# Front section rework: the first 2048 adaLN modulation columns move to a column-tiled TensorE product, and the xa projection is split by sequence half

A Trainium2 kernel in raw Bass, reviewed for correctness before it was run.

## The reference

~~~python
import jax, jax.numpy as jnp
from jax import lax
import numpy as np
D_MODEL = 1024
BATCH = 1
SEQ = 1024
DEPTH = 1
D_MIX = D_MODEL
D_LRU = D_MIX // 2
D_SGU = D_MIX - D_LRU
LRU_HEADS = 8
LRU_HEAD_DIM = D_LRU // LRU_HEADS
CONV_WIDTH = 4
LRU_C = 8.0
SGU_HEADS = 8
SGU_HEAD_DIM = D_SGU // SGU_HEADS
CHUNK = 128
N_EXPERTS = 32
TOP_K = 4
D_EXPERT = D_MODEL
SWIGLU_ALPHA = 1.702
SWIGLU_LIMIT = 7.0
EXPERT_BLOCK = 128
EPS = 1e-6
kernel_name = 'hymba_style_rglru_sgu_moe_adaln_layer'
def rmsnorm(x, g):
    xf = x.astype(jnp.float32)
    y = xf * lax.rsqrt(jnp.mean(xf * xf, axis=-1, keepdims=True) + EPS)
    return (y * g.astype(jnp.float32)).astype(x.dtype)
def layernorm(x, g, b):
    xf = x.astype(jnp.float32)
    mu = jnp.mean(xf, axis=-1, keepdims=True)
    var = jnp.mean(jnp.square(xf - mu), axis=-1, keepdims=True)
    y = (xf - mu) * lax.rsqrt(var + EPS)
    return (y * g.astype(jnp.float32) + b.astype(jnp.float32)).astype(x.dtype)
def rg_lru_group(xa, ya, conv_w, conv_b, wr, br, wi, bi, lam):
    bsz, s, ch = xa.shape
    xc = lax.conv_general_dilated(
        xa, conv_w[:, None, :].astype(xa.dtype), window_strides=(1,),
        padding=[(CONV_WIDTH - 1, 0)], dimension_numbers=('NWC', 'WIO', 'NWC'),
        feature_group_count=ch) + conv_b.astype(xa.dtype)
    xh = xc.reshape(bsz, s, LRU_HEADS, LRU_HEAD_DIM)
    rec = jnp.einsum('bshi,hio->bsho', xh, wr.astype(xa.dtype)).reshape(bsz, s, ch)
    inp = jnp.einsum('bshi,hio->bsho', xh, wi.astype(xa.dtype)).reshape(bsz, s, ch)
    r_gate = jax.nn.sigmoid(rec.astype(jnp.float32) + br.astype(jnp.float32))
    i_gate = jax.nn.sigmoid(inp.astype(jnp.float32) + bi.astype(jnp.float32))
    log_a = -LRU_C * r_gate * jax.nn.softplus(-lam.astype(jnp.float32))
    a = jnp.exp(log_a)
    mult = jnp.sqrt(-jnp.expm1(2.0 * log_a))
    bterm = mult * i_gate * xc.astype(jnp.float32)
    def combine(left, right):
        a1, b1 = left
        a2, b2 = right
        return a1 * a2, a2 * b1 + b2
    _, h = lax.associative_scan(combine, (a, bterm), axis=1)
    return (h * ya.astype(jnp.float32)).astype(xa.dtype)
def sgu_group(u, v, ln_g, ln_b, w_s, b_s):
    bsz, s, ch = v.shape
    v = layernorm(v, ln_g, ln_b)
    vh = v.reshape(bsz, s // CHUNK, CHUNK, SGU_HEADS, SGU_HEAD_DIM)
    causal = jnp.tril(jnp.ones((CHUNK, CHUNK), dtype=bool))
    wm = jnp.where(causal[None], w_s, 0.0).astype(v.dtype)
    mixed = jnp.einsum('hts,bnshe->bnthe', wm, vh) + b_s.T.astype(v.dtype)[None, None, :, :, None]
    return u * mixed.reshape(bsz, s, ch)
def moe(h, router_w, router_b, w_gu, b_gu, w_down, b_down):
    bsz, s, d = h.shape
    n_tok = bsz * s
    hf = h.reshape(n_tok, d)
    logits = (hf @ router_w).astype(jnp.float32) + router_b.astype(jnp.float32)
    top_logit, top_e = lax.top_k(logits, TOP_K)
    gates = jax.nn.softmax(top_logit, axis=-1)
    n_assign = n_tok * TOP_K
    flat_e = top_e.reshape(n_assign).astype(jnp.int32)
    order = jnp.argsort(flat_e)
    sorted_e = flat_e[order]
    sorted_tok = (order // TOP_K).astype(jnp.int32)
    sorted_gate = gates.reshape(n_assign)[order]
    counts = jnp.bincount(flat_e, length=N_EXPERTS).astype(jnp.int32)
    padded = (counts + EXPERT_BLOCK - 1) // EXPERT_BLOCK * EXPERT_BLOCK
    pad_end = jnp.cumsum(padded)
    pad_start = pad_end - padded
    grp_start = jnp.cumsum(counts) - counts
    dest = pad_start[sorted_e] + jnp.arange(n_assign, dtype=jnp.int32) - grp_start[sorted_e]
    n_rows = n_assign + N_EXPERTS * EXPERT_BLOCK
    n_blocks = n_rows // EXPERT_BLOCK
    row_tok = jnp.full((n_rows,), n_tok, jnp.int32).at[dest].set(sorted_tok)
    row_gate = jnp.zeros((n_rows,), jnp.float32).at[dest].set(sorted_gate)
    block_start = jnp.arange(n_blocks, dtype=jnp.int32) * EXPERT_BLOCK
    block_e = jnp.minimum(jnp.searchsorted(pad_end, block_start, side='right'), N_EXPERTS - 1)
    hf_pad = jnp.concatenate([hf, jnp.zeros((1, d), hf.dtype)], axis=0)
    xs = hf_pad[row_tok].reshape(n_blocks, EXPERT_BLOCK, d)
    def expert_block(args):
        xb, e = args
        gu = xb @ w_gu[e] + b_gu[e]
        g, lin = jnp.split(gu, 2, axis=-1)
        g = jnp.minimum(g, SWIGLU_LIMIT)
        lin = jnp.clip(lin, -SWIGLU_LIMIT, SWIGLU_LIMIT)
        act = g * jax.nn.sigmoid(SWIGLU_ALPHA * g) * (lin + 1.0)
        return act @ w_down[e] + b_down[e]
    ys = lax.map(expert_block, (xs, block_e)).reshape(n_rows, d)
    ys = ys.astype(jnp.float32) * row_gate[:, None]
    out = jnp.zeros((n_tok + 1, d), jnp.float32).at[row_tok].add(ys)[:n_tok]
    return out.reshape(bsz, s, d).astype(h.dtype)
def setup_inputs(seed: int = 0) -> dict:
    key = jax.random.key(seed)
    ks = jax.random.split(key, 32)
    f32 = jnp.float32
    L = DEPTH
    def nrm(k, shape, scale):
        return jax.random.normal(k, shape, f32) * scale
    def gain(k, shape):
        return 1.0 + 0.1 * jax.random.normal(k, shape, f32)
    a0 = jax.random.uniform(ks[12], (L, D_LRU), f32, 0.9, 0.999)
    a_base = a0 ** (1.0 / LRU_C)
    lru_lambda = jnp.log(a_base) - jnp.log1p(-a_base)
    return {
        'x': nrm(ks[0], (BATCH, SEQ, D_MODEL), 1.0),
        'c': nrm(ks[1], (BATCH, D_MODEL), 1.0),
        'ada_w': nrm(ks[2], (L, D_MODEL, 6 * D_MODEL), 0.5 * D_MODEL ** -0.5),
        'ada_b': nrm(ks[3], (L, 6 * D_MODEL), 0.02),
        'norm1_g': gain(ks[4], (L, D_MODEL)),
        'w_in': nrm(ks[5], (L, D_MODEL, 2 * D_MIX), D_MODEL ** -0.5),
        'conv_w': nrm(ks[6], (L, CONV_WIDTH, D_LRU), CONV_WIDTH ** -0.5),
        'conv_b': nrm(ks[7], (L, D_LRU), 0.02),
        'lru_wr': nrm(ks[8], (L, LRU_HEADS, LRU_HEAD_DIM, LRU_HEAD_DIM), LRU_HEAD_DIM ** -0.5),
        'lru_br': nrm(ks[9], (L, D_LRU), 0.1),
        'lru_wi': nrm(ks[10], (L, LRU_HEADS, LRU_HEAD_DIM, LRU_HEAD_DIM), LRU_HEAD_DIM ** -0.5),
        'lru_bi': nrm(ks[11], (L, D_LRU), 0.1),
        'lru_lambda': lru_lambda,
        'sgu_ln_g': gain(ks[13], (L, D_SGU)),
        'sgu_ln_b': nrm(ks[14], (L, D_SGU), 0.02),
        'sgu_w': nrm(ks[15], (L, SGU_HEADS, CHUNK, CHUNK), 0.5 * CHUNK ** -0.5),
        'sgu_b': 1.0 + nrm(ks[16], (L, SGU_HEADS, CHUNK), 0.1),
        'gnorm_lru_g': gain(ks[17], (L, D_LRU)),
        'gnorm_sgu_g': gain(ks[18], (L, D_SGU)),
        'w_out': nrm(ks[19], (L, D_MIX, D_MODEL), D_MIX ** -0.5),
        'norm2_g': gain(ks[20], (L, D_MODEL)),
        'router_w': nrm(ks[21], (L, D_MODEL, N_EXPERTS), D_MODEL ** -0.5),
        'router_b': nrm(ks[22], (L, N_EXPERTS), 0.01),
        'exp_w_gu': nrm(ks[23], (L, N_EXPERTS, D_MODEL, 2 * D_EXPERT), D_MODEL ** -0.5),
        'exp_b_gu': nrm(ks[24], (L, N_EXPERTS, 2 * D_EXPERT), 0.02),
        'exp_w_down': nrm(ks[25], (L, N_EXPERTS, D_EXPERT, D_MODEL), D_EXPERT ** -0.5),
        'exp_b_down': nrm(ks[26], (L, N_EXPERTS, D_MODEL), 0.02),
        'final_g': gain(ks[27], (D_MODEL,)),
    }
def reference(x, c, ada_w, ada_b, norm1_g, w_in, conv_w, conv_b, lru_wr, lru_br, lru_wi, lru_bi,
              lru_lambda, sgu_ln_g, sgu_ln_b, sgu_w, sgu_b, gnorm_lru_g, gnorm_sgu_g, w_out,
              norm2_g, router_w, router_b, exp_w_gu, exp_b_gu, exp_w_down, exp_b_down, final_g):
    c_act = jax.nn.silu(c)
    h = x
    for l in range(DEPTH):
        mod = c_act @ ada_w[l] + ada_b[l]
        sh1, sc1, g1, sh2, sc2, g2 = jnp.split(mod[:, None, :], 6, axis=-1)
        z = rmsnorm(h, norm1_g[l]) * (1.0 + sc1) + sh1
        proj = z @ w_in[l]
        xa, ya, u, v = jnp.split(proj, [D_LRU, 2 * D_LRU, 2 * D_LRU + D_SGU], axis=-1)
        o_lru = rg_lru_group(xa, jax.nn.gelu(ya), conv_w[l], conv_b[l], lru_wr[l], lru_br[l],
                             lru_wi[l], lru_bi[l], lru_lambda[l])
        o_sgu = sgu_group(jax.nn.gelu(u), jax.nn.gelu(v), sgu_ln_g[l], sgu_ln_b[l], sgu_w[l], sgu_b[l])
        heads = jnp.concatenate([rmsnorm(o_lru, gnorm_lru_g[l]), rmsnorm(o_sgu, gnorm_sgu_g[l])], axis=-1)
        h = h + g1 * (heads @ w_out[l])
        z2 = rmsnorm(h, norm2_g[l]) * (1.0 + sc2) + sh2
        h = h + g2 * moe(z2, router_w[l], router_b[l], exp_w_gu[l], exp_b_gu[l], exp_w_down[l], exp_b_down[l])
    return rmsnorm(h, final_g)
_drawn_inputs = setup_inputs
def setup_inputs(seed=0):
    import zlib
    import numpy as np
    out = dict(_drawn_inputs(seed))
    spreads = {}
    factors = {'conv_b': 2.976,
     'lru_br': 7.272,
     'lru_bi': 4.824,
     'sgu_ln_g': 5.187,
     'sgu_ln_b': 50.203,
     'router_b': 4.954,
     'exp_b_gu': 8.0,
     'exp_b_down': 8.0,
     'sgu_b': 3.448}
    for name, (base, spread) in spreads.items():
        noise = np.random.default_rng([zlib.crc32(name.encode()), seed]).standard_normal(out[name].shape)
        drawn = base * np.exp(spread * noise) if base else spread * noise
        out[name] = __import__('jax').numpy.asarray(drawn.astype(out[name].dtype))
    for name, factor in factors.items():
        out[name] = (out[name] * factor).astype(out[name].dtype)
    return out
~~~

## The kernel before

This version passed the check below.

Parts that the change does not touch are left out, as marked.

~~~python
from contextlib import ExitStack
import concourse.bass as bass
from concourse import mybir
F32 = mybir.dt.float32
BF16 = mybir.dt.bfloat16
I32 = mybir.dt.int32
ACT = mybir.ActivationFunctionType
ALU = mybir.AluOpType
AX = mybir.AxisListType
P = 128
D = 1024
S = 1024
KT = D // P
TT = S // P
BANK = 512
DL = 512
CT = DL // P
NE = 32
TOPK = 4
SLOTS = 128
NB = S // SLOTS
UNIT = 32
UMAX = SLOTS // UNIT
MAX_ITEMS = NE + S * TOPK // SLOTS
MAX_UNITS = NE + S * TOPK // UNIT
ROUND = float(2 ** 23)
EPS = 1e-6
ALPHA = 1.702
LIMIT = 7.0
NEG = -3.0e38
TRASH = SLOTS
SEMW = 16
PARAM_ROWS = [("c", 8), ("norm1_g", 8), ("norm2_g", 8), ("conv_b", 4), ("lru_br", 4), ("lru_bi", 4),
              ("lru_lambda", 4), ("gnorm_lru_g", 4), ("gnorm_sgu_g", 4), ("conv_w", 16), ("ada_b", 48)]
ROW = {}
# ... lines 36 to 39 left out
NROWS = _n
SH1, SC1, G1, SH2, SC2, G2 = (8 * i for i in range(6))
DENSE = [("ada", 0), ("ada", 1), ("ada", 2), ("ada", 3), ("win", 0), ("ada", 4), ("ada", 5), ("win", 1),
         ("ada", 6), ("ada", 7), ("win", 2), ("ada", 8), ("ada", 9), ("win", 3), ("ada", 10), ("ada", 11),
         ("wout", 0), ("wout", 1)]
DENSE_AT = {key: n for n, key in enumerate(DENSE)}
DENSE_SLOTS = 4
CHUNKS = 12
SLOT_OF_PAIR = (2, 3, 4, 0, 1, 5)
IT_E, IT_B, IT_UNITS, IT_BEFORE = range(4)
CUM_ITEMS, CUM_UNITS = 4 * P, 4 * P + NE
BIAS = 768
def bank_jobs():
    jobs = [("cols", 0, "dve")]
    jobs += [("mod", j, "dve") for j in range(4)]
    jobs += [("zT", (k, th), "dve" if k % 2 else "act") for th in range(2) for k in range(KT)]
    jobs += [("xa", (m, th), "dve") for m in range(CT) for th in range(2)]
    jobs += [("mod", j, "dve") for j in (4, 5)]
    jobs += [("g1row", q, "dve") for q in range(2)]
    jobs += [("wm", q, "dve") for q in range(2)]
    def gates(ct):
        return [(g, (ct, th), "act") for g in ("rec", "inp") for th in range(2)]
    for ct in range(CT):
        jobs += [("ya", (ct, th), "act") for th in range(2)]
        if ct >= 1:
            jobs += gates(ct - 1)
        if ct == 2:
            jobs += [("mod", 6, "dve")]
    for m in range(CT):
        jobs += [("u", (m, th), "act") for th in range(2)]
# ... lines 70 to 94 left out
JOBS = bank_jobs()
JOB = {(name, i): n for n, (name, i, _) in enumerate(JOBS)}
BANKS = 8
def drained_before(n, who):
    return sum(j[2] == who for j in JOBS[:n + 1])
def drained_by(n):
    who = JOBS[n][2]
    return who, sum(j[2] == who for j in JOBS[:n + 1])
def build(nc, ins, out):
# ... lines 104 to 107 left out
    hs_rows = nc.dram_tensor("hs_rows", (S + TRASH, D), F32, kind="Internal").ap()
    acc_rows = nc.dram_tensor("acc_rows", (S + TRASH, D), F32, kind="Internal").ap()
    with ExitStack() as ctx:
        def sb(name, shape, dt=F32):
            return ctx.enter_context(nc.sbuf_tensor(name, shape, dt))
        def sem(name):
            return ctx.enter_context(nc.semaphore(name))
        big = sb("big", [P, 6, 4096])
        r1 = sb("r1", [P, 8192])
        r2 = sb("r2", [P, 16384])
        psum = ctx.enter_context(nc.psum_tensor("psum", [P, BANKS, BANK], F32))
        def ring(key):
            return big[:, DENSE_AT[key] % DENSE_SLOTS, :].rearrange("p (k n) -> p k n", k=8)
        lru_t = big[:, 4, :].rearrange("p (i n) -> p i n", i=4)
        s5 = big[:, 5, :]
        ln_g = s5[:, 0:512]
        ln_b = s5[:, 512:1024]
        sgu_bias = s5[:, 1024:1536].rearrange("p (h t) -> p h t", h=4)
        wmT = s5[:, 1536:2560].rearrange("p (h t) -> p h t", h=8)
        wr_bd = s5[:, 2560:3072].rearrange("p (c n) -> p c n", c=CT)
        wi_bd = s5[:, 3072:3584].rearrange("p (c n) -> p c n", c=CT)
        router_w = s5[:, 3584:3840].rearrange("p (k e) -> p k e", k=KT)
        zT = r1[:, :].rearrange("p (k n) -> p k n", k=KT)
        h_rows = r1[:, :].rearrange("p (t n) -> p t n", t=TT)
        xaT = r2[:, 0:4096].rearrange("p (c n) -> p c n", c=CT)
        v_rows = r2[:, 4096:8192].rearrange("p (t n) -> p t n", t=TT)
        yaT = r2[:, 8192:12288].rearrange("p (c n) -> p c n", c=CT)
# ... lines 135 to 163 left out
        rsum = rt[:, 1408:1416]
        before_b = consts_b[:, 0:P]
        ones_b = consts_b[:, P:2 * P]
        sel_b = consts_b[:, 2 * P:2 * P + TT * NE].rearrange("p (t e) -> p t e", t=TT)
        gtmp = rt[:, 1416:1672].rearrange("p (t e) -> p t e", t=TT)
        items_i = rt[0:1, 0:CUM_UNITS + NE].bitcast(I32)
        ex4 = rt[:, 1672:1704].rearrange("p (t i) -> p t i", t=TT)
        ident = sb("ident", [P, P])
        ones = sb("ones", [P, P])
        before = lru_t[:, 0, 0:P]
        prow = r2[:, 0:P]
        cols = sb("cols", [P, NROWS])
        cact = sb("cact", [P, KT])
        mod = sb("mod", [P, 48])
        scale1 = sb("scale1", [P, KT])
        scale2 = sb("scale2", [P, KT])
        gacc = sb("gacc", [P, 2, 512])
        g1row = sb("g1row", [P, D])
        zero = sb("zero", [P, 256])
        ssum = sb("ssum", [P, TT])
        srt = sb("srt", [P, TT])
        rstd = sb("rstd", [P, TT])
        eps = sb("eps", [P, 1])
        tiny = sb("tiny", [P, 1])
        sp = sb("sp", [P, 8, CT])
# ... lines 189 to 306 left out
        def wait_drained(eng, n):
            who, count = drained_by(n)
            eng.wait_ge(act_drained if who == "act" else dve_drained, count)
        LAST_ACT = sum(j[2] == "act" for j in JOBS)
        LAST_DVE = sum(j[2] == "dve" for j in JOBS)
# ... lines 312 to 322 left out
        def chunk_source(e, q):
            if q < 8:
                return w_gu[e, q * P:(q + 1) * P, :]
            return w_down[e, (q - 8) * 256:(q - 7) * 256, :].rearrange("(k p) n -> p k n", p=P)
        block = ctx.enter_context(nc.Block())
        @block.sync
        def _(sp_):
            for name, rows in PARAM_ROWS:
                src = ins[name]
                pat = {2: "a (r p) -> (a r) p", 3: "a w (r p) -> (a w r) p"}[len(src.shape)]
                sp_.dma_start(prow[ROW[name]:ROW[name] + rows, :], src.rearrange(pat, p=P)).then_inc(param_in, SEMW)
            for n, (kind, j) in enumerate(DENSE):
                if n == DENSE_SLOTS:
                    for t in range(TT):
                        sp_.dma_start(x_rows[:, t, :], x[t * P:(t + 1) * P, :]).then_inc(x_in[t], SEMW)
                if n >= DENSE_SLOTS:
                    old, i = DENSE[n - DENSE_SLOTS]
                    if old == "ada":
                        sp_.wait_ge(gemv_made, i + 1)
                    else:
                        last = ("v", TT - 1) if i == 3 else (("xa", "ya", "u")[i], (CT - 1, 1))
                        sp_.wait_ge(filled, JOB[last] + 1)
                w = {"ada": ada_w, "win": w_in, "wout": w_out}[kind]
                sp_.dma_start(ring((kind, j)), w[:, j * 512:(j + 1) * 512].rearrange("(k p) n -> p k n", p=P)
                              ).then_inc(dense_in[n % DENSE_SLOTS], SEMW)
            sp_.wait_ge(filled, JOB[("v", TT - 1)] + 1)
            for t in range(TT):
                sp_.dma_start(h_rows[:, t, :], x[t * P:(t + 1) * P, :]).then_inc(xr_in[t], SEMW)
            def bias_in_rows(e):
                at = (e % 2) * BIAS
                for j in range(4):
                    rows = bias_rows[32 * j:32 * j + 32, at:at + BIAS]
                    sp_.dma_start(rows[:, 0:512].rearrange("p (a n) -> p a n", a=2),
                                  ins["exp_b_gu"][0, e:e + 1, :].rearrange("o (a n) -> o a n", a=2)
                                  [:, :, 256 * j:256 * j + 256].broadcast_to([UNIT, 2, 256])).then_inc(bias_in, SEMW)
                    sp_.dma_start(rows[:, 512:768],
                                  ins["exp_b_down"][0, e:e + 1, 256 * j:256 * j + 256].broadcast_to([UNIT, 256])
                                  ).then_inc(bias_in, SEMW)
            for q in range(CHUNKS):
                if q == 0:
                    sp_.wait_ge(gemv_made, 12)
                if q == 4:
                    sp_.wait_ge(filled, JOB[("ssq", (1, 1))] + 1)
# ... lines 366 to 392 left out
                sp_.dma_start(h_rows[:, t, :], acc_rows[t * P:(t + 1) * P, :]).then_inc(fin_in[t], SEMW)
            for t in range(TT):
                sp_.wait_ge(fin_made, t + 1)
                sp_.dma_start(out_rows[t * P:(t + 1) * P, :], h_rows[:, t, :]).then_inc(stored, SEMW)
            sp_.wait_ge(stored, SEMW * TT)
        @block.gpsimd
        def _(pool):
            chain = [0]
            def link(ins_):
                chain[0] += 1
                ins_.then_inc(pool_chain, 1)
                pool.wait_ge(pool_chain, chain[0])
            link(pool.memset(ident[:, :], 0.0))
            link(pool.affine_select(out=ident[:, :], in_=ident[:, :], compare_op=ALU.not_equal, fill=1.0, base=0,
                                    pattern=[[-1, P]], channel_multiplier=1))
            link(pool.memset(ones[:, :], 1.0))
            link(pool.memset(before[:, :], 1.0))
            link(pool.affine_select(out=before[:, :], in_=before[:, :], compare_op=ALU.is_gt, fill=0.0, base=0,
                                    pattern=[[1, P]], channel_multiplier=-1))
            link(pool.tensor_copy(before_b, before[:, :]))
            link(pool.tensor_copy(ones_b, ones[:, :]))
            link(pool.memset(eps[:, :], EPS))
            link(pool.memset(tiny[:, :], 1e-30))
            link(pool.memset(s5[:, 2560:3584], 0.0))
            link(pool.iota(iota_e[:, :], pattern=[[1, NE]], base=0, channel_multiplier=0,
# ... lines 418 to 431 left out
            pool.memset(zero[:, :], 0.0).then_inc(const_made, 1)
            pool.wait_ge(gemv_made, 3)
            pool.dma_start(wm_raw, ins["sgu_w"][0].rearrange("h t s -> t h s")).then_inc(wm_in, SEMW)
            for s in range(2):
# ... lines 436 to 446 left out
            for rows in (hs_rows, acc_rows):
                pool.dma_start(rows[S:S + P, :].rearrange("p (a n) -> p a n", a=4),
                               zero[:, :].unsqueeze(1).broadcast_to([P, 4, 256])).then_inc(hs_out, SEMW)
            pool.wait_ge(dve_drained, drained_by(JOB[("wm", 1)])[1])
            pool.affine_select(out=wmT, in_=wmT, compare_op=ALU.is_ge, fill=0.0, base=0,
                               pattern=[[0, 8], [1, P]], channel_multiplier=-1).then_inc(wm_masked, 1)
# ... lines 453 to 467 left out
            pool.tensor_tensor(gacc[:, :, :].rearrange("p q (i n) -> p (q i) n", i=4),
                               ident[:, :].unsqueeze(1).broadcast_to([P, 8, P]),
                               mod[:, G2:G2 + 8].unsqueeze(2).broadcast_to([P, 8, P]), ALU.mult).then_inc(g2_diag_made, 1)
            pool.wait_ge(filled, JOB[("lg", 0)] + 1)
            link(pool.iota(iota_s, pattern=[[1, S]], base=1, channel_multiplier=0,
# ... lines 473 to 529 left out
        def _(act):
            chain = [0]
            def link(ins_):
                chain[0] += 1
                ins_.then_inc(act_chain, 1)
                act.wait_ge(act_chain, chain[0])
            def take(name, i):
                n = JOB[(name, i)]
                act.wait_ge(filled, n + 1)
                return bank_of(n)
            act.wait_ge(const_made, 1)
            act.wait_ge(dve_drained, 1)
            act.activation(cact[:, :], cols[:, ROW["c"]:ROW["c"] + 8], ACT.Silu).then_inc(cact_made, 1)
            for t in range(TT):
                act.wait_ge(x_in[t], SEMW)
                link(act.activation(r1[:, 0:D], x_rows[:, t, :], ACT.Square, accum_out=ssum[:, t:t + 1]))
                act.activation(srt[:, t:t + 1], ssum[:, t:t + 1], ACT.Sqrt, bias=eps[:, 0:1], scale=1.0 / D
                               ).then_inc(sqrt_made, 1)
            act.wait_ge(affine_made, 1)
            for th in range(2):
                for k in range(0, KT, 2):
                    b = take("zT", (k, th))
                    act.activation(zT[:, k, th * 512:(th + 1) * 512], b, ACT.Identity, bias=mod[:, SH1 + k:SH1 + k + 1],
                                   scale=scale1[:, k:k + 1]).then_inc(act_drained, 1)
            act.wait_ge(sp_exp, 1)
            act.activation(sp[:, 2, :], sp[:, 1, :], ACT.Exp, scale=-1.0).then_inc(sp_exp, 1)
            def gelu(name, i, dst):
                b = take(name, i)
                act.activation(dst, b, ACT.Gelu_apprx_tanh).then_inc(act_drained, 1)
            def gates(ct):
                if ct == 0:
# ... lines 561 to 563 left out
                for g, bias, i in (("rec", "lru_br", 1), ("inp", "lru_bi", 2)):
                    for th in range(2):
                        b = take(g, (ct, th))
                        ins_ = act.activation(lru_t[:, i, th * 512:(th + 1) * 512], b, ACT.Sigmoid,
                                              bias=cols[:, ROW[bias] + ct:ROW[bias] + ct + 1])
                        ins_.then_inc(act_drained, 1)
                act.wait_ge(act_drained, drained_by(JOB[("inp", (ct, 1))])[1])
                link(act.activation(lru_t[:, 3, :], lru_t[:, 1, :], ACT.Exp, scale=sp[:, 7, ct:ct + 1]))
                act.activation(lru_t[:, 1, :], lru_t[:, 1, :], ACT.Tanh, scale=sp[:, 6, ct:ct + 1]).then_inc(decay_made, 1)
                act.wait_ge(mult2_made, ct + 1)
                act.activation(lru_t[:, 0, :], lru_t[:, 0, :], ACT.Sqrt, bias=tiny[:, 0:1]).then_inc(mult_made, 1)
            def group_squares(grp, th):
                act.wait_ge(sgu_made if grp else lru_made, 4 * th + 4 if grp else CT)
                src = uT if grp else yaT
                act.activation(lru_t[:, :, th * 512:(th + 1) * 512], src[:, :, th * 512:(th + 1) * 512], ACT.Square
                               ).then_inc(squares, 1)
            def group_root(grp, th):
                b = take("ssq", (grp, th))
                act.activation(xaT[:, 2 * grp + th, 0:512], b, ACT.Sqrt, bias=eps[:, 0:1], scale=1.0 / DL
                               ).then_inc(act_drained, 1)
            for ct in range(CT):
                for th in range(2):
# ... lines 586 to 626 left out
            for th in range(2):
                for t in range(4 * th, 4 * th + 4):
                    norm_h(t)
                for k in range(0, KT, 2):
# ... lines 631 to 633 left out
                    act.activation(z2T[:, k, :], b, ACT.Identity, bias=mod[:, SH2 + k:SH2 + k + 1],
                                   scale=scale2[:, k:k + 1]).then_inc(act_drained, 1)
                b = take("lgT", th)
                if th == 0:
                    act.wait_ge(mixpar_in, SEMW * 10)
                act.activation(lgT_sb[:, th * 512:(th + 1) * 512], b[0:NE, :], ACT.Identity, bias=rbias[:, 0:1]
                               ).then_inc(act_drained, 1)
            act.wait_ge(top_made, 1)
            act.activation(ex4, ex4, ACT.Exp).then_inc(exp_made, 1)
            act.activation(gate, gate, ACT.Exp).then_inc(exp_made, 1)
            def modulate(turn, half):
                act.wait_ge((z1_made, z2_made)[half], turn + 1)
                for i in range(4):
# ... lines 647 to 701 left out
        def _(pe):
            def open_bank(name, i):
                n = JOB[(name, i)]
                if n >= BANKS:
                    wait_drained(pe, n - BANKS)
                return bank_of(n)
            def dense_ready(key):
                n = DENSE_AT[key]
                pe.wait_ge(dense_in[n % DENSE_SLOTS], SEMW * (n // DENSE_SLOTS + 1))
            def mod_cols(j):
                b = open_bank("mod", j)
                pe.wait_ge(gemv_made, j + 1)
                for i in range(4):
                    last = pe.matmul(b[:, i:i + 1], gacc[:, j % 2, i * P:(i + 1) * P], ones[:, 0:1],
                                     start=(i == 0), stop=True, skip_group_check=True)
                last.then_inc(filled, 1)
            def gate_row(name, q):
                b = open_bank(name, q)
                pe.wait_ge(diag_made, q + 1)
                pe.matmul(b, ones[:, :], gacc[:, q, :], start=True, stop=True).then_inc(filled, 1)
            def project(name, key, m, th):
                b = open_bank(name, (m, th))
                w = ring(key)
                for k in range(KT):
                    last = pe.matmul(b, w[:, k, m * P:(m + 1) * P], zT[:, k, th * 512:(th + 1) * 512],
                                     start=(k == 0), stop=(k == KT - 1))
                last.then_inc(filled, 1)
            pe.wait_ge(param_in, SEMW * len(PARAM_ROWS))
            pe.wait_ge(const_made, 1)
            b = open_bank("cols", 0)
            pe.transpose(b[:, 0:NROWS], prow[0:NROWS, :], ident[0:NROWS, 0:NROWS]).then_inc(filled, 1)
            for j in range(4):
                mod_cols(j)
            for th in range(2):
                pe.wait_ge(x_scaled, 4 * th + 4)
                for k in range(KT):
                    b = open_bank("zT", (k, th))
                    for i in range(4):
                        last = pe.transpose(b[:, i * P:(i + 1) * P], x_rows[:, 4 * th + i, k * P:(k + 1) * P], ident[:, :])
                    last.then_inc(filled, 1)
            dense_ready(("win", 0))
            for who, drained in (("act", act_drained), ("dve", dve_drained)):
                pe.wait_ge(drained, drained_before(JOB[("zT", (KT - 1, 1))], who))
            for m in range(CT):
                for th in range(2):
                    project("xa", ("win", 0), m, th)
            for j in (4, 5):
                mod_cols(j)
            for q in range(2):
                gate_row("g1row", q)
            pe.wait_ge(wm_in, SEMW)
            for q in range(2):
                b = open_bank("wm", q)
                for i in range(4):
                    last = pe.transpose(b[:, i * P:(i + 1) * P], wm_raw[:, 4 * q + i, :], ident[:, :])
                last.then_inc(filled, 1)
            def gates(ct):
# ... lines 759 to 764 left out
            def sum_squares(grp, th):
                b = open_bank("ssq", (grp, th))
                if (grp, th) == (1, 0):
# ... lines 768 to 772 left out
                    return
                pe.wait_ge(squares_summed, 3 if grp else th + 1)
                pe.matmul(b, ones[:, :], xaT[:, 2 * grp + th, 512:1024], start=True, stop=True).then_inc(filled, 1)
            dense_ready(("win", 1))
            pe.wait_ge(mixpar_in, SEMW * 10)
# ... lines 778 to 853 left out
            b = open_bank("lg", 0)
            pe.wait_ge(act_drained, drained_by(JOB[("lgT", 1)])[1])
            for t in range(TT):
                last = pe.transpose(b[:, t * NE:(t + 1) * NE], lgT_sb[:, t * P:(t + 1) * P], ident[0:NE, 0:NE])
# ... lines 858 to 879 left out
            last.then_inc(filled, 1)
            pe.wait_ge(act_drained, LAST_ACT)
            pe.wait_ge(dve_drained, LAST_DVE)
            def make_list(turn):
                pe.wait_ge(hot_made, turn + 1)
# ... lines 885 to 920 left out
            def wait_unit(sem_, n):
                pe.reg_add(level, before_, n)
                pe.wait_ge(sem_, level)
            def gate_and_linear(u, half, release=None):
                for k in range(4 * half, 4 * half + 4):
                    if u == 0:
# ... lines 927 to 936 left out
            def transpose_act(u):
# ... lines 938 to 940 left out
                last.then_inc(at_made, 1)
            def down(u, first, last_f, release=None):
                for f in range(first, last_f):
                    if f == 0:
# ... lines 945 to 1023 left out
        def _(dve):
            chain = [0]
            def link(ins_):
                chain[0] += 1
                ins_.then_inc(dve_chain, 1)
                dve.wait_ge(dve_chain, chain[0])
            def take(name, i):
                n = JOB[(name, i)]
                dve.wait_ge(filled, n + 1)
                return bank_of(n)
            def col(name, i=0, n=1):
                return cols[:, ROW[name] + i:ROW[name] + i + n]
            b = take("cols", 0)
            dve.tensor_copy(cols[:, :], b[:, 0:NROWS]).then_inc(dve_drained, 1)
            dve.wait_ge(dve_drained, 1)
            link(dve.tensor_scalar(sp[:, 0, :], col("lru_lambda", 0, 4), -1.0, None, ALU.mult))
            dve.tensor_tensor(sp[:, 1, :], col("lru_lambda", 0, 4), sp[:, 0, :], ALU.max).then_inc(sp_exp, 1)
            def mod_products(j):
                n = DENSE_AT[("ada", j)]
                dve.wait_ge(dense_in[n % DENSE_SLOTS], SEMW * (n // DENSE_SLOTS + 1))
                if j >= 2:
                    dve.wait_ge(filled, JOB[("mod", j - 2)] + 1)
                w, a = ring(("ada", j)), gacc[:, j % 2, :]
                link(dve.tensor_scalar(a, w[:, 0, :], cact[:, 0:1], None, ALU.mult))
                for k in range(1, KT):
                    ins_ = dve.scalar_tensor_tensor(out=a, in0=w[:, k, :], scalar=cact[:, k:k + 1], in1=a,
                                                    op0=ALU.mult, op1=ALU.add)
                    if k < KT - 1:
                        link(ins_)
                ins_.then_inc(gemv_made, 1)
            def mod_add(j):
                b = take("mod", j)
                dve.tensor_tensor(mod[:, 4 * j:4 * j + 4], b[:, 0:4], col("ada_b", 4 * j, 4), ALU.add
                                  ).then_inc(dve_drained, 1)
            dve.wait_ge(cact_made, 1)
            mod_products(0)
            mod_products(1)
            mod_add(0)
            mod_products(2)
            mod_add(1)
            mod_products(3)
            mod_add(2)
            mod_add(3)
            dve.wait_ge(dve_drained, drained_by(JOB[("mod", 3)])[1])
            link(dve.tensor_scalar(scale1[:, :], mod[:, SC1:SC1 + 8], 1.0, None, ALU.add))
            dve.tensor_tensor(scale1[:, :], scale1[:, :], col("norm1_g", 0, 8), ALU.mult).then_inc(affine_made, 1)
            dve.wait_ge(affine_made, 1)
            def modulate(name, th, dst, scale, shift):
                for k in range(1, KT, 2):
                    b = take(name, (k, th))
                    dve.tensor_scalar(dst(k), b, scale[:, k:k + 1], mod[:, shift + k:shift + k + 1], ALU.mult, ALU.add
                                      ).then_inc(dve_drained, 1)
            for t in range(TT):
                dve.wait_ge(sqrt_made, t + 1)
                link(dve.reciprocal(rstd[:, t:t + 1], srt[:, t:t + 1]))
                dve.tensor_scalar(x_rows[:, t, :], x_rows[:, t, :], rstd[:, t:t + 1], None, ALU.mult).then_inc(x_scaled, 1)
            for th in range(2):
                modulate("zT", th, lambda k: zT[:, k, th * 512:(th + 1) * 512], scale1, SH1)
            dve.wait_ge(sp_exp, 2)
            link(dve.tensor_scalar(sp[:, 3, :], sp[:, 2, :], 2.0, None, ALU.add))
            link(dve.reciprocal(sp[:, 3, :], sp[:, 3, :]))
            link(dve.tensor_tensor(sp[:, 3, :], sp[:, 3, :], sp[:, 2, :], ALU.mult))
            link(dve.tensor_tensor(sp[:, 4, :], sp[:, 3, :], sp[:, 3, :], ALU.mult))
            link(dve.tensor_scalar(sp[:, 5, :], sp[:, 4, :], 1.0 / 17, None, ALU.mult))
            for d in (15, 13, 11, 9, 7, 5, 3):
                link(dve.scalar_tensor_tensor(out=sp[:, 5, :], in0=sp[:, 5, :], scalar=1.0 / d, in1=sp[:, 4, :],
                                              op0=ALU.add, op1=ALU.mult))
            link(dve.scalar_tensor_tensor(out=sp[:, 5, :], in0=sp[:, 5, :], scalar=1.0, in1=sp[:, 3, :],
                                          op0=ALU.add, op1=ALU.mult))
            link(dve.tensor_scalar(sp[:, 0, :], sp[:, 0, :], 0.0, None, ALU.max))
            link(dve.scalar_tensor_tensor(out=sp[:, 5, :], in0=sp[:, 5, :], scalar=2.0, in1=sp[:, 0, :],
                                          op0=ALU.mult, op1=ALU.add))
            link(dve.tensor_scalar(sp[:, 6, :], sp[:, 5, :], 8.0, None, ALU.mult))
            dve.tensor_scalar(sp[:, 7, :], sp[:, 5, :], -8.0, None, ALU.mult).then_inc(sp_made, 1)
            def conv(ct):
                w = [col("conv_w", 4 * j + ct) for j in range(4)]
# ... lines 1100 to 1106 left out
            def recurrence(ct):
                dve.wait_ge(act_drained, drained_by(JOB[("inp", (ct, 1))])[1])
                link(dve.tensor_tensor(lru_t[:, 2, :], lru_t[:, 2, :], lru_t[:, 0, :], ALU.mult))
                dve.wait_ge(decay_made, ct + 1)
                link(dve.tensor_tensor(lru_t[:, 0, :], lru_t[:, 3, :], lru_t[:, 3, :], ALU.mult))
                dve.scalar_tensor_tensor(out=lru_t[:, 0, :], in0=lru_t[:, 0, :], scalar=1.0, in1=lru_t[:, 1, :],
                                         op0=ALU.add, op1=ALU.mult).then_inc(mult2_made, 1)
                dve.wait_ge(mult_made, ct + 1)
                link(dve.tensor_tensor(lru_t[:, 2, :], lru_t[:, 2, :], lru_t[:, 0, :], ALU.mult))
                link(dve.tensor_tensor_scan(lru_t[:, 0, :], lru_t[:, 3, :], lru_t[:, 2, :], 0.0, ALU.mult, ALU.add))
                dve.tensor_tensor(yaT[:, ct, :], yaT[:, ct, :], lru_t[:, 0, :], ALU.mult).then_inc(lru_made, 1)
                dve.wait_ge(lru_made, ct + 1)
            for m in range(CT):
                for th in range(2):
                    b = take("xa", (m, th))
                    dve.tensor_copy(xaT[:, m, th * 512:(th + 1) * 512], b).then_inc(dve_drained, 1)
                if m == 0:
                    dve.wait_ge(dve_drained, drained_by(JOB[("xa", (0, 1))])[1])
                    conv(0)
                if m < 2:
                    mod_products(4 + m)
            dve.wait_ge(dve_drained, drained_by(JOB[("xa", (CT - 1, 1))])[1])
            def gate_rows(name, first, dst):
                for q in range(2):
                    for i in range(4):
                        k = first + 4 * q + i
                        ins_ = dve.tensor_scalar(gacc[:, q, i * P:(i + 1) * P], ident[:, :], mod[:, k:k + 1], None, ALU.mult)
                        if i < 3:
                            link(ins_)
                    ins_.then_inc(diag_made, 1)
                for q in range(2):
                    b = take(name, q)
                    dve.tensor_copy(dst[:, q * 512:(q + 1) * 512], b).then_inc(dve_drained, 1)
            mod_add(4)
            mod_add(5)
            dve.wait_ge(dve_drained, drained_by(JOB[("mod", 5)])[1])
            gate_rows("g1row", G1, g1row)
            for q in range(2):
                b = take("wm", q)
                dve.tensor_copy(wmT[:, 4 * q:4 * q + 4, :], b.rearrange("p (h t) -> p h t", h=4)).then_inc(dve_drained, 1)
            def norm_heads(grp, th, src, gain):
                dve.wait_ge(act_drained, drained_by(JOB[("ssq", (grp, th))])[1])
                link(dve.reciprocal(xaT[:, 2 * grp + th, 512:1024], xaT[:, 2 * grp + th, 0:512]))
                for ct in range(CT):
# ... lines 1151 to 1180 left out
            def normalise_v(half):
                for t in range(4 * half, 4 * half + 4):
                    dve.wait_ge(act_drained, drained_by(JOB[("v", t)])[1])
                    link(dve.bn_stats(bn6[:, :], v_rows[:, t, :]))
                    ins_ = dve.bn_aggr(bn2[:, t, :], bn6[:, :])
# ... lines 1186 to 1193 left out
            def gate_sgu(half):
                for t in range(4 * half, 4 * half + 4):
                    b = take("mix", t)
                    tmp = gacc[:, t % 2, :].rearrange("p (h t) -> p h t", h=4)
                    dve.tensor_tensor(tmp, b.rearrange("p (h t) -> p h t", h=4), sgu_bias, ALU.add
                                      ).then_inc(dve_drained, 1)
                    dve.wait_ge(dve_drained, drained_by(JOB[("mix", t)])[1])
                    u = uT[:, :, t * P:(t + 1) * P]
                    dve.tensor_tensor(u, u, tmp, ALU.mult).then_inc(sgu_made, 1)
            normalise_v(0)
            mod_add(10)
            mod_add(11)
            dve.wait_ge(dve_drained, drained_by(JOB[("mod", 11)])[1])
            link(dve.tensor_scalar(scale2[:, :], mod[:, SC2:SC2 + 8], 1.0, None, ALU.add))
            link(dve.tensor_tensor(scale2[:, :], scale2[:, :], col("norm2_g", 0, 8), ALU.mult))
# ... lines 1209 to 1213 left out
            def residual(t):
                dve.wait_ge(xr_in[t], SEMW)
                for dh in range(2):
                    b = take("wo", (t, dh))
                    n = JOB[("wo", (t, dh))]
                    dve.tensor_tensor(gacc[:, dh, :], b, g1row[:, dh * 512:(dh + 1) * 512], ALU.mult
                                      ).then_inc(dve_drained, 1)
                    dve.wait_ge(dve_drained, drained_by(n)[1])
                    hh = h_rows[:, t, dh * 512:(dh + 1) * 512]
                    ins_ = dve.tensor_tensor(hh, gacc[:, dh, :], hh, ALU.add)
                ins_.then_inc(h_made, 1)
            for t in range(TT):
# ... lines 1226 to 1234 left out
                for i in {0: (), 1: (), 2: (0, 1, 2), 4: (), 5: (4, 5)}.get(t, (t,)):
                    dve.wait_ge(h_root, i + 1)
                    dve.reciprocal(rstd[:, i:i + 1], srt[:, i:i + 1]).then_inc(h_rstd, 1)
            dve.wait_ge(filled, JOB[("lgT", 0)] + 1)
            modulate("z2T", 1, lambda k: z2T[:, k, :], scale2, SH2)
            b = take("lg", 0)
            link(dve.memset(lg36[:, :, NE:NE + 4], NEG))
            dve.tensor_copy(lg36[:, :, 0:NE], b[:, 0:TT * NE].rearrange("p (t e) -> p t e", t=TT)).then_inc(dve_drained, 1)
            dve.wait_ge(dve_drained, drained_by(JOB[("lg", 0)])[1])
            for t in range(TT):
                ins_ = dve.max(out=top8[:, t, :], in_=lg36[:, t, 0:NE])
# ... lines 1246 to 1258 left out
            link(dve.tensor_reduce(rsum, ex4, AX.X, ALU.add))
            dve.reciprocal(rsum, rsum).then_inc(rsum_made, 1)
            b = take("rank", 0)
            link(dve.tensor_copy(run_off[:, :], b[:, TT * NE:(TT + 1) * NE]))
            dve.scalar_tensor_tensor(out=rank, in0=b[:, 0:TT * NE].rearrange("p (t e) -> p t e", t=TT), scalar=1.0,
                                     in1=sel, op0=ALU.add, op1=ALU.mult).then_inc(dve_drained, 1)
            dve.wait_ge(dve_drained, drained_by(JOB[("rank", 0)])[1])
            count, nitem, cum, mask, tmp, zero_e, nunit, cumu, own = (it_f[:, i, :] for i in range(9))
            item_e, item_b, item_u, item_j, items_b, units_b, units_e = (it_c[:, i:i + 1] for i in range(7))
# ... lines 1268 to 1292 left out
            b = take("g2b", 0)
            dve.tensor_copy(g2_rows, b[:, 0:256]).then_inc(dve_drained, 1)
            b = take("items", 0)
            link(dve.tensor_copy(items_i[0:1, CUM_ITEMS:CUM_ITEMS + NE], cum[0:1, :]))
            link(dve.tensor_copy(items_i[0:1, CUM_UNITS:CUM_UNITS + NE], cumu[0:1, :]))
            dve.tensor_copy(items_i[0:1, 0:4 * P], b[0:1, 0:4 * P]).then_inc(dve_drained, 1)
            dve.wait_ge(dve_drained, drained_by(JOB[("items", 0)])[1])
            dve.sem_inc(items_ready, 1)
            def make_onehot(turn):
# ... lines 1302 to 1325 left out
            READ_STEPS = 5
# ... lines 1327 to 1333 left out
            STEPS = 2 + READ_STEPS
            with dve.Fori(0, total) as g:
# ... lines 1336 to 1347 left out
                def activate(u):
# ... lines 1349 to 1355 left out
                    dve.wait_ge(gate_biased, prior + (u + 1))
                    dve.tensor_scalar(gate_u, gate_u, LIMIT, None, ALU.min).then_inc(gate_made, 1)
                    dve.wait_ge(lin_biased, prior + (u + 1))
                    dve.tensor_scalar(lin_u, lin_u, LIMIT + 1.0, 1.0 - LIMIT, ALU.min, ALU.max).then_inc(lin_made, 1)
# ... lines 1360 to 1395 left out
            for t in range(TT):
                dve.wait_ge(fin_root, t + 1)
                dve.reciprocal(rstd[:, t:t + 1], srt[:, t:t + 1]).then_inc(fin_rstd, 1)
                dve.wait_ge(fin_rstd, t + 1)
                dve.scalar_tensor_tensor(out=h_rows[:, t, :], in0=h_rows[:, t, :], scalar=rstd[:, t:t + 1],
                                         in1=final_g, op0=ALU.mult, op1=ALU.mult).then_inc(fin_made, 1)
_INS = ['x', 'c', 'ada_w', 'ada_b', 'norm1_g', 'w_in', 'conv_w', 'conv_b', 'lru_wr', 'lru_br', 'lru_wi', 'lru_bi',
        'lru_lambda', 'sgu_ln_g', 'sgu_ln_b', 'sgu_w', 'sgu_b', 'gnorm_lru_g', 'gnorm_sgu_g', 'w_out', 'norm2_g',
        'router_w', 'router_b', 'exp_w_gu', 'exp_b_gu', 'exp_w_down', 'exp_b_down', 'final_g']
def kernel(**inputs):
# ... lines 1406 to 1411 left out
    for name in _INS:
        a = _np.ascontiguousarray(inputs[name])
        arrays[f"in_{name}_dram"] = a
        ins[name] = nc.dram_tensor(f"in_{name}_dram", a.shape, _mybir.dt.from_np(a.dtype), kind="ExternalInput").ap()
    out = nc.dram_tensor("out_dram", (1, S, D), _mybir.dt.float32, kind="ExternalOutput").ap()
# ... lines 1417 to 1420 left out
~~~

## The change

The shift and scale that the first norm needs were computed as four VectorE products over 512-column blocks of `ada_w`. They are now computed on TensorE: row pairs of `ada_w[:, 0:2048]` stream in, SiLU(c) is the first of 32 stationary columns, and four 32-partition column tiles accumulate into one bank. A copy and four small selecting matmuls turn the four result rows into the 16 `mod` columns. This frees VectorE to scale x rows early, and the `zT` transposes and `xa` projections run one sequence half at a time so that the halves overlap.

~~~diff
--- before.py
+++ after.py
@@ -49,12 +49,12 @@
 IT_E, IT_B, IT_UNITS, IT_BEFORE = range(4)
 CUM_ITEMS, CUM_UNITS = 4 * P, 4 * P + NE
 BIAS = 768
 def bank_jobs():
-    jobs = [("cols", 0, "dve")]
-    jobs += [("mod", j, "dve") for j in range(4)]
-    jobs += [("zT", (k, th), "dve" if k % 2 else "act") for th in range(2) for k in range(KT)]
-    jobs += [("xa", (m, th), "dve") for m in range(CT) for th in range(2)]
+    jobs = [("cols", 0, "dve"), ("ada", 0, "dve"), ("mods", 0, "dve")]
+    for th in range(2):
+        jobs += [("zT", (k, th), "dve" if k % 2 else "act") for k in range(KT)]
+        jobs += [("xa", (m, th), "dve") for m in range(CT)]
     jobs += [("mod", j, "dve") for j in (4, 5)]
     jobs += [("g1row", q, "dve") for q in range(2)]
     jobs += [("wm", q, "dve") for q in range(2)]
     def gates(ct):
@@ -117,8 +117,10 @@
         r2 = sb("r2", [P, 16384])
         psum = ctx.enter_context(nc.psum_tensor("psum", [P, BANKS, BANK], F32))
         def ring(key):
             return big[:, DENSE_AT[key] % DENSE_SLOTS, :].rearrange("p (k n) -> p k n", k=8)
+        def ada_pair(j):
+            return big[:, j, :].rearrange("p (k n) -> p k n", k=2)
         lru_t = big[:, 4, :].rearrange("p (i n) -> p i n", i=4)
         s5 = big[:, 5, :]
         ln_g = s5[:, 0:512]
         ln_b = s5[:, 512:1024]
@@ -172,9 +174,10 @@
         ones = sb("ones", [P, P])
         before = lru_t[:, 0, 0:P]
         prow = r2[:, 0:P]
         cols = sb("cols", [P, NROWS])
-        cact = sb("cact", [P, KT])
+        cact_cols = sb("cact_cols", [P, KT, UNIT])
+        cact = cact_cols[:, :, 0]
         mod = sb("mod", [P, 48])
         scale1 = sb("scale1", [P, KT])
         scale2 = sb("scale2", [P, KT])
         gacc = sb("gacc", [P, 2, 512])
@@ -331,18 +334,22 @@
                 src = ins[name]
                 pat = {2: "a (r p) -> (a r) p", 3: "a w (r p) -> (a w r) p"}[len(src.shape)]
                 sp_.dma_start(prow[ROW[name]:ROW[name] + rows, :], src.rearrange(pat, p=P)).then_inc(param_in, SEMW)
             for n, (kind, j) in enumerate(DENSE):
-                if n == DENSE_SLOTS:
-                    for t in range(TT):
+                if n in (DENSE_SLOTS, DENSE_SLOTS + 1):
+                    for t in range(4 * (n - DENSE_SLOTS), 4 * (n - DENSE_SLOTS) + 4):
                         sp_.dma_start(x_rows[:, t, :], x[t * P:(t + 1) * P, :]).then_inc(x_in[t], SEMW)
                 if n >= DENSE_SLOTS:
                     old, i = DENSE[n - DENSE_SLOTS]
                     if old == "ada":
                         sp_.wait_ge(gemv_made, i + 1)
                     else:
                         last = ("v", TT - 1) if i == 3 else (("xa", "ya", "u")[i], (CT - 1, 1))
                         sp_.wait_ge(filled, JOB[last] + 1)
+                if n < DENSE_SLOTS:
+                    sp_.dma_start(ada_pair(j), ada_w[2 * P * j:2 * P * (j + 1), 0:2048].rearrange("(k p) n -> p k n", p=P)
+                                  ).then_inc(dense_in[n], SEMW)
+                    continue
                 w = {"ada": ada_w, "win": w_in, "wout": w_out}[kind]
                 sp_.dma_start(ring((kind, j)), w[:, j * 512:(j + 1) * 512].rearrange("(k p) n -> p k n", p=P)
                               ).then_inc(dense_in[n % DENSE_SLOTS], SEMW)
             sp_.wait_ge(filled, JOB[("v", TT - 1)] + 1)
@@ -401,8 +408,9 @@
             def link(ins_):
                 chain[0] += 1
                 ins_.then_inc(pool_chain, 1)
                 pool.wait_ge(pool_chain, chain[0])
+            link(pool.memset(cact_cols[:, :, :], 0.0))
             link(pool.memset(ident[:, :], 0.0))
             link(pool.affine_select(out=ident[:, :], in_=ident[:, :], compare_op=ALU.not_equal, fill=1.0, base=0,
                                     pattern=[[-1, P]], channel_multiplier=1))
             link(pool.memset(ones[:, :], 1.0))
@@ -538,9 +546,9 @@
                 act.wait_ge(filled, n + 1)
                 return bank_of(n)
             act.wait_ge(const_made, 1)
             act.wait_ge(dve_drained, 1)
-            act.activation(cact[:, :], cols[:, ROW["c"]:ROW["c"] + 8], ACT.Silu).then_inc(cact_made, 1)
+            act.activation(cact, cols[:, ROW["c"]:ROW["c"] + 8], ACT.Silu).then_inc(cact_made, 1)
             for t in range(TT):
                 act.wait_ge(x_in[t], SEMW)
                 link(act.activation(r1[:, 0:D], x_rows[:, t, :], ACT.Square, accum_out=ssum[:, t:t + 1]))
                 act.activation(srt[:, t:t + 1], ssum[:, t:t + 1], ACT.Sqrt, bias=eps[:, 0:1], scale=1.0 / D
@@ -729,22 +737,36 @@
             pe.wait_ge(param_in, SEMW * len(PARAM_ROWS))
             pe.wait_ge(const_made, 1)
             b = open_bank("cols", 0)
             pe.transpose(b[:, 0:NROWS], prow[0:NROWS, :], ident[0:NROWS, 0:NROWS]).then_inc(filled, 1)
-            for j in range(4):
-                mod_cols(j)
+            b = open_bank("ada", 0)
+            pe.wait_ge(cact_made, 1)
+            for n in range(4):
+                dense_ready(("ada", n))
+                for kk in range(2):
+                    k = 2 * n + kk
+                    for i in range(4):
+                        last = pe.matmul(b[32 * i:32 * i + 32, :], cact_cols[:, k, :], ada_pair(n)[:, kk, 512 * i:512 * i + 512],
+                                         start=(k == 0), stop=(k == KT - 1), skip_group_check=True)
+                last.then_inc(gemv_made, 1)
+            pe.sem_inc(filled, 1)
+            b = open_bank("mods", 0)
+            wait_drained(pe, JOB[("ada", 0)])
+            for i in range(4):
+                last = pe.matmul(b[:, 4 * i:4 * i + 4], gacc[:, 0, i * P:(i + 1) * P], ident[:, 0:P:UNIT],
+                                 start=(i == 0), stop=True, skip_group_check=True)
+            last.then_inc(filled, 1)
             for th in range(2):
                 pe.wait_ge(x_scaled, 4 * th + 4)
                 for k in range(KT):
                     b = open_bank("zT", (k, th))
                     for i in range(4):
                         last = pe.transpose(b[:, i * P:(i + 1) * P], x_rows[:, 4 * th + i, k * P:(k + 1) * P], ident[:, :])
                     last.then_inc(filled, 1)
-            dense_ready(("win", 0))
-            for who, drained in (("act", act_drained), ("dve", dve_drained)):
-                pe.wait_ge(drained, drained_before(JOB[("zT", (KT - 1, 1))], who))
-            for m in range(CT):
-                for th in range(2):
+                dense_ready(("win", 0))
+                for who, drained in (("act", act_drained), ("dve", dve_drained)):
+                    pe.wait_ge(drained, drained_before(JOB[("zT", (KT - 1, th))], who))
+                for m in range(CT):
                     project("xa", ("win", 0), m, th)
             for j in (4, 5):
                 mod_cols(j)
             for q in range(2):
@@ -1040,9 +1062,9 @@
             dve.tensor_tensor(sp[:, 1, :], col("lru_lambda", 0, 4), sp[:, 0, :], ALU.max).then_inc(sp_exp, 1)
             def mod_products(j):
                 n = DENSE_AT[("ada", j)]
                 dve.wait_ge(dense_in[n % DENSE_SLOTS], SEMW * (n // DENSE_SLOTS + 1))
-                if j >= 2:
+                if j >= 6:
                     dve.wait_ge(filled, JOB[("mod", j - 2)] + 1)
                 w, a = ring(("ada", j)), gacc[:, j % 2, :]
                 link(dve.tensor_scalar(a, w[:, 0, :], cact[:, 0:1], None, ALU.mult))
                 for k in range(1, KT):
@@ -1054,32 +1076,37 @@
             def mod_add(j):
                 b = take("mod", j)
                 dve.tensor_tensor(mod[:, 4 * j:4 * j + 4], b[:, 0:4], col("ada_b", 4 * j, 4), ALU.add
                                   ).then_inc(dve_drained, 1)
+            def scale_x(t):
+                dve.wait_ge(sqrt_made, t + 1)
+                link(dve.reciprocal(rstd[:, t:t + 1], srt[:, t:t + 1]))
+                dve.tensor_scalar(x_rows[:, t, :], x_rows[:, t, :], rstd[:, t:t + 1], None, ALU.mult).then_inc(x_scaled, 1)
             dve.wait_ge(cact_made, 1)
-            mod_products(0)
-            mod_products(1)
-            mod_add(0)
-            mod_products(2)
-            mod_add(1)
-            mod_products(3)
-            mod_add(2)
-            mod_add(3)
-            dve.wait_ge(dve_drained, drained_by(JOB[("mod", 3)])[1])
+            b = take("ada", 0)
+            dve.tensor_copy(gacc[:, 0, :], b).then_inc(dve_drained, 1)
+            scale_x(0)
+            b = take("mods", 0)
+            dve.tensor_tensor(mod[:, 0:16].rearrange("p (i b) -> p b i", b=4), b[:, 0:16].rearrange("p (b i) -> p b i", b=4),
+                              col("ada_b", 0, 16).rearrange("p (i b) -> p b i", b=4), ALU.add).then_inc(dve_drained, 1)
+            dve.wait_ge(dve_drained, drained_by(JOB[("mods", 0)])[1])
             link(dve.tensor_scalar(scale1[:, :], mod[:, SC1:SC1 + 8], 1.0, None, ALU.add))
             dve.tensor_tensor(scale1[:, :], scale1[:, :], col("norm1_g", 0, 8), ALU.mult).then_inc(affine_made, 1)
             dve.wait_ge(affine_made, 1)
             def modulate(name, th, dst, scale, shift):
                 for k in range(1, KT, 2):
                     b = take(name, (k, th))
                     dve.tensor_scalar(dst(k), b, scale[:, k:k + 1], mod[:, shift + k:shift + k + 1], ALU.mult, ALU.add
                                       ).then_inc(dve_drained, 1)
-            for t in range(TT):
-                dve.wait_ge(sqrt_made, t + 1)
-                link(dve.reciprocal(rstd[:, t:t + 1], srt[:, t:t + 1]))
-                dve.tensor_scalar(x_rows[:, t, :], x_rows[:, t, :], rstd[:, t:t + 1], None, ALU.mult).then_inc(x_scaled, 1)
-            for th in range(2):
-                modulate("zT", th, lambda k: zT[:, k, th * 512:(th + 1) * 512], scale1, SH1)
+            for t in range(1, 4):
+                scale_x(t)
+            modulate("zT", 0, lambda k: zT[:, k, 0:512], scale1, SH1)
+            for t in range(4, TT):
+                scale_x(t)
+            for m in range(CT):
+                b = take("xa", (m, 0))
+                dve.tensor_copy(xaT[:, m, 0:512], b).then_inc(dve_drained, 1)
+            modulate("zT", 1, lambda k: zT[:, k, 512:1024], scale1, SH1)
             dve.wait_ge(sp_exp, 2)
             link(dve.tensor_scalar(sp[:, 3, :], sp[:, 2, :], 2.0, None, ALU.add))
             link(dve.reciprocal(sp[:, 3, :], sp[:, 3, :]))
             link(dve.tensor_tensor(sp[:, 3, :], sp[:, 3, :], sp[:, 2, :], ALU.mult))
@@ -1116,11 +1143,10 @@
                 link(dve.tensor_tensor_scan(lru_t[:, 0, :], lru_t[:, 3, :], lru_t[:, 2, :], 0.0, ALU.mult, ALU.add))
                 dve.tensor_tensor(yaT[:, ct, :], yaT[:, ct, :], lru_t[:, 0, :], ALU.mult).then_inc(lru_made, 1)
                 dve.wait_ge(lru_made, ct + 1)
             for m in range(CT):
-                for th in range(2):
-                    b = take("xa", (m, th))
-                    dve.tensor_copy(xaT[:, m, th * 512:(th + 1) * 512], b).then_inc(dve_drained, 1)
+                b = take("xa", (m, 1))
+                dve.tensor_copy(xaT[:, m, 512:1024], b).then_inc(dve_drained, 1)
                 if m == 0:
                     dve.wait_ge(dve_drained, drained_by(JOB[("xa", (0, 1))])[1])
                     conv(0)
                 if m < 2:
~~~

## The check

The check is the build for the chip, then a run in the instruction-level simulator with its race detector on. The run must end, and the outputs must be finite and agree with the reference within bounds. The ways it can end:

A. it passes
B. a data race: two accesses to the same memory (SBUF, PSUM or DRAM) that nothing orders, a PSUM bank conflict among them
C. a semaphore race: a wait that different increments can meet, or an increment or clear that is not ordered with a wait and can change what the wait sees
D. deadlock or hang: instructions wait on each other for ever, whether the build finds the cycle, the simulator stops, or the run times out
E. NaN or inf turns up in an output or on the way
F. wrong values: finite, but they differ from the reference by more than the check allows
G. a read of memory that was never written or still holds another tile's data, or an access out of bounds
H. the build refuses the kernel: no space, an operand or instruction that the hardware rules do not allow, or a check of the builder such as low-precision accumulation
I. the chip stops the program with an error

## The review, before the run

**Values and layout.** Row 32i of the `ada` bank holds columns 512i..512i+511. The `mods` matmul with `ident[:, 0:P:UNIT]` puts gacc[32b, 128i+m] in PSUM column 4i+b, whose modulation index is 4b+i. The add writes mod[4i+b] from PSUM[4b+i] and indexes `ada_b` the same way. This is right, and it fills SH1 and SC1 (0..15).

**Uninitialised reads.** `cact_cols` is zeroed by Pool in the chain before `const_made`. ACT waits for that before it writes column 0. With M = 32 in four quadrants, all 128 rows of the bank are written, so the full copy into `gacc` is finite.

**Written-bits.** Each `start=(k == 0)` covers one quadrant, and the four column tiles lie in different quadrants. The PSUM page of the Trainium skill says clearing is per bank and quadrant, so the groups do not clear each other. In `mods`, only i = 0 starts, as in `mod_cols`.

**Job order.** cols 0, ada 1, mods 2, zT half 0 at 3–10, xa half 0 at 11–14, zT half 1 at 15–22, xa half 1 at 23–26. The VectorE drain order matches this: zT half 0, x scaling, xa half 0, zT half 1, xa half 1. zT(4,1) is job 19 and needs job 11 drained, which VectorE does before it modulates half 1. No cycle was found.

**Counts.** `gemv_made` gets 4 from PE and 8 from VectorE (j = 4..11), so the waits up to 12 hold. Ring slots 0..3 are refilled at `gemv_made` 1..4, after PE has read each pair. `dense_in` still gets 16 per slot use. ACT squares all eight x tiles, and rows 4–7 are now queued after a wait for `gemv_made` 1 only, which PE reaches without them.

**Buffer reuse.** `gacc[:, 0]` is rewritten by `mod_products(4)` only after VectorE took `mods`. The early `xaT` writes would matter if `x_rows` overlapped r2[0:4096]. The x loads never waited for `prow` at r2[0:128] to be read, so `x_rows` very likely lies elsewhere. zT halves are disjoint columns.

**Space.** `cact_cols` adds 992 bytes per partition. `big`, `r1` and `r2` take 192 KiB of about 208. The visible small tensors take roughly 12 KiB, and the hidden ones are unknown.

**Least trusted place: publishing the `ada` bank.** The last matmul of each pair carries `last.then_inc(gemv_made, 1)`. `filled` is then raised by a separate `pe.sem_inc(filled, 1)`, with no wait between them.

VectorE's `b = take("ada", 0)` waits only for `filled` >= 2, then runs `dve.tensor_copy(gacc[:, 0, :], b)`. That semaphore value comes from the standalone increment, not from a matmul's completion. The same skill page says a standalone sequencer increment waits only for earlier instructions to be dispatched.

The last pair has eight matmuls of 512 columns. Those still queued or draining may be writing bank 1 while VectorE reads it. VectorE never waits on `gemv_made` 4, and PE does not wait for it before the increment. So nothing orders the final accumulations into the bank before the copy.

The existing kernel treats this form differently: before `dve.sem_inc(items_ready, 1)` it waits for `dve_drained` of the items job. Every other visible `filled` increment is attached to a matmul or transpose. A `pe.wait_ge(gemv_made, 4)` before the increment would close the gap. The later `mods` fill is attached to its matmul, so the first failure should be the PE-write against VectorE-read pair on the `ada` bank.

It would pass only if the simulator retires a PE semaphore instruction behind earlier matmuls.

A 0.23, B 0.59, C 0.05, D 0.02, E 0.01, F 0.03, G 0.01, H 0.05, I 0.01

Forecast: B

## The result

The version failed with a data race.

~~~text
PsumBankConflict: PSUM bank conflict (core 0): DVE READ(psum) and the earlier PE WRITE(psum) both use PSUM bank 1, partitions 0-31, and nothing orders them: the earlier instruction is PE instruction #30 and engine DVE is only synchronized with PE instructions through #1. Two engines may not access one 2048-byte PSUM bank within the same 32-partition quadrant at the same time, reads included and whether or not their bytes overlap (here partitions 0-31 on PE and 0-127 on DVE): the bank is one single-ported RAM per partition and the hardware does not arbitrate. On trn2 the NEFF runs to completion and NRT reports TRAINIUM_NC_ERROR_TYPE_PSUM_COLLISION (NRT_EXEC_COMPLETED_WITH_ERR, code 1004), a colliding read can return corrupted data and a colliding Activation or DVE write is mostly dropped; measured for every pairing of a PE write, an Activation read or write and a DVE read or write in one block, clean across quadrants and across banks. Order the two with a semaphore wait, or put them on different banks. (neuron-cc's scheduler fences such pairs, in a pass concourse does not run; Tile serializes the accesses to each PSUM bank.)
Prior Instruction I-2282 :  PE Matmult out=[dt.float32@psum_set+512:[[4096, 32], [1, 512]]] in=[dt.float32@big_set+14336:[[24576, 128], [1, 512]], dt.float32@cact_cols_set+224:[[256, 128], [1, 32]]] start_tensor_calc=False stop_tensor_calc=True tile_size=(128, 32) tile_position=(0, 0) 
Current Instruction I-3709 : DVE TensorCopy wait:S[filled]>=2 out=[dt.float32@gacc_set:[[1024, 128], [1, 512]]] in=[dt.float32@psum_set+512:[[4096, 128], [1, 512]]]  update:S[dve_drained]++1
~~~

## The repair

A later version passed the same check. Against the failing version:

~~~diff
--- before.py
+++ after.py
@@ -741,25 +741,26 @@
             b = open_bank("ada", 0)
             pe.wait_ge(cact_made, 1)
             for n in range(4):
                 dense_ready(("ada", n))
                 for kk in range(2):
                     k = 2 * n + kk
                     for i in range(4):
                         last = pe.matmul(b[32 * i:32 * i + 32, :], cact_cols[:, k, :], ada_pair(n)[:, kk, 512 * i:512 * i + 512],
                                          start=(k == 0), stop=(k == KT - 1), skip_group_check=True)
-                last.then_inc(gemv_made, 1)
-            pe.sem_inc(filled, 1)
+                last.then_inc(gemv_made if n < 3 else filled, 1)
             b = open_bank("mods", 0)
             wait_drained(pe, JOB[("ada", 0)])
             for i in range(4):
                 last = pe.matmul(b[:, 4 * i:4 * i + 4], gacc[:, 0, i * P:(i + 1) * P], ident[:, 0:P:UNIT],
                                  start=(i == 0), stop=True, skip_group_check=True)
+                if i == 0:
+                    last.then_inc(gemv_made, 1)
             last.then_inc(filled, 1)
             for th in range(2):
                 pe.wait_ge(x_scaled, 4 * th + 4)
                 for k in range(KT):
                     b = open_bank("zT", (k, th))
                     for i in range(4):
                         last = pe.transpose(b[:, i * P:(i + 1) * P], x_rows[:, 4 * th + i, k * P:(k + 1) * P], ident[:, :])
                     last.then_inc(filled, 1)
                 dense_ready(("win", 0))
~~~

## Which parts matter

Each of these was run through the same check:

- only the part of the repair at lines 750 to 751 (from `last.then_inc(gemv_made, 1)`) of the failing version: deadlocked ("DeadlockException: Deadlock detected! / simulate(): machine quiescent with 38 timeline(s) still parked — deadlock: /   core 0 I-1575: parked on SemWait { wait: SyncWait { sync_type: semaphore, id: 126, ant_name: Some("dve_drained"), wait_mode: sem_ge_imm, wait_value: Some(25), wait_reg: None }, receive_overhead_ns: 35 }")
- only the part of the repair at lines 757 to 757 (from `last.then_inc(filled, 1)`) of the failing version: failed with a data race, as before

## Why

The fault is how PE publishes the `ada` bank. In the loop over `n`, the last matmul of each pair carries `last.then_inc(gemv_made, 1)`. The bank itself is announced by a standalone `pe.sem_inc(filled, 1)`, with no wait between the two. VectorE's `b = take("ada", 0)` waits for `filled` to reach 2, because `ada` is job 1, and then runs `dve.tensor_copy(gacc[:, 0, :], b)`. VectorE never waits on `gemv_made` there.

The first of those two counts sits on the `cols` transpose, so it proves that transpose complete. The second sits on no matmul, so it does not prove that any of the 32 accumulating matmuls is complete.

The message fits this count. The earlier instruction reads `cact_cols_set+224`, which is 7 × 32, so k = 7. It reads `big_set+14336`, which is 3 × 4096 + 2048, so pair 3, kk = 1, i = 0. It writes bank 1, partitions 0-31, and is the last writer of that quadrant.

Counting the `cols` transpose as PE instruction 1, this is matmul 29 of 32, hence #30. "Only synchronized with PE instructions through #1" is then that transpose. The reader is the `TensorCopy` with `wait:S[filled]>=2`.

The repair puts the `filled` increment on the last matmul of pair 3, with `last.then_inc(gemv_made if n < 3 else filled, 1)`, and drops the `sem_inc`. The increment now fires when that matmul completes. PE matmuls complete in program order, so all 32 writes are done before the copy may start. This is a cure: it creates the missing order.

It also takes away PE's fourth `gemv_made`. The other hunk restores it on the first `mods` matmul, which follows `wait_drained(pe, JOB[("ada", 0)])`, so pair 3 has been read by then.

The partial runs separate the two roles. The second hunk alone still raced as before, so it does not cure the race. The first hunk alone deadlocked, and the counts show how.

- PE's part of `gemv_made` is 3. In VectorE's order `mod_products(4)` and `mod_products(5)` come first, then `mod_add(4)` and `mod_add(5)`. The total at that point is 5.
- In PE's order `mod_cols(4)` comes first and needs 5, so it passes. `mod_cols(5)` follows and needs 6.
- The next increment could come only from `mod_products(6)`, which is not among VectorE's visible steps up to `mod_add(5)`. `mod_add(5)` waits for the `filled` count that `mod_cols(5)` has yet to give.

So PE waits for VectorE and VectorE waits for PE. The parked wait shown is `dve_drained` at 25. Counting VectorE jobs gives cols 1, ada 2, mods 3, then 7, 11, 15 and 19 through `zT` and `xa`, 21 after `mod` 4 and 5, 23 after `g1row`, and 25 after `wm`. That matches Pool's wait for `("wm", 1)`, a bystander of the cycle.

A `pe.wait_ge(gemv_made, 4)` before the old `sem_inc` should also order the copy, since only PE has raised `gemv_made` by then. This was not run. The evidence shows one of the 38 parked timelines, so the PE and VectorE waits are derived from the code rather than printed. The column tiling, the row selection by `ident[:, 0:P:UNIT]` and the split by halves are unchanged in the version that passed.

## On a chip

It can do harm on a chip. The PSUM page of the Trainium skill says a standalone sequencer increment can fire while matmuls are in flight, and that a PE write and a VectorE read on one bank and quadrant at the same time raise a collision, with wrong data mostly returned to the reader. The copy could also take sums that lack the last terms; how often the two would overlap in this kernel was not measured.

## The review in hindsight

The review was right in both letter and cause. The deciding step was to ask which instruction carries the count that VectorE waits for: "That semaphore value comes from the standalone increment, not from a matmul's completion." It then checked that VectorE does not wait on `gemv_made` 4 and that PE does not wait for it before the increment, which closed the other visible routes to an order.

It also set the new form beside the existing one, where `dve.sem_inc(items_ready, 1)` is preceded by a wait for the producer's completion. The message named the pair it predicted, a PE write and a VectorE read on the `ada` bank, with the wait at `filled` 2.

Its count of `gemv_made`, 4 from PE and 8 from VectorE, is the budget that the first hunk alone broke. The `pe.wait_ge(gemv_made, 4)` it proposed was not run.

## What to carry to other kernels

When one compute engine's result is announced by a semaphore, check that the increment sits on the last producing instruction or on a later compute instruction of that engine, or that a wait for its completion or an explicit drain stands before a standalone increment. A standalone sequencer increment that comes later in program order on the same engine does not by itself prove that earlier matmuls have finished. When an increment moves from one semaphore to another, recount the one it left: here a single missing `gemv_made` turned the race fix into a deadlock.
